# A change to a kernel

A Trainium2 kernel in raw Bass. Each change is traced through the code before it is run; then its result is given, and at the end why.

## The inputs

From the reference program:

~~~python
D_MODEL = 1024
BATCH = 1
SEQ = 256
DEPTH = 2
N_A_LAYERS = DEPTH // 2
N_B_LAYERS = DEPTH - N_A_LAYERS
RMS_EPS = 1e-6
RET_HEADS = D_MODEL // 256
RET_QK_DIM = D_MODEL // RET_HEADS
RET_V_DIM = 2 * D_MODEL // RET_HEADS
RET_IN_WIDTH = 6 * D_MODEL
RET_CHUNK = 128
RET_ROT_BASE = 10000.0
GN_EPS = 1e-6
ATT_HEADS = 16
ATT_HEAD_DIM = D_MODEL // ATT_HEADS
DIL_GROUPS = ((128, 1), (512, 4), (2048, 16))
N_GROUPS = 3
ATT_BLOCK = 128
ROPE_THETA = 500000.0
ROPE_DIMS = ATT_HEAD_DIM // 4
Q_WIDTH = N_GROUPS * ATT_HEADS * ATT_HEAD_DIM
D_FF = 2816
CONV_WIDTH = 3
CTX_LEN = 256
GRID_W = 64
FN_GROUPS = 4
FN_GROUP_DIM = 128
FN_WIDTH = FN_GROUPS * FN_GROUP_DIM
DA_HEADS = 4
DA_HEAD_DIM = 64
DA_V_DIM = 2 * DA_HEAD_DIM
DA_QK_WIDTH = DA_HEADS * 2 * DA_HEAD_DIM
DA_V_WIDTH = DA_HEADS * DA_V_DIM
DA_Q_BLOCK = 128
NA_HEADS = 8
NA_HEAD_DIM = 64
NA_WIDTH = NA_HEADS * NA_HEAD_DIM
NA_ROWS = 8
NA_COLS = 16
NA_Q_BLOCK_W = 16
NA_K_BLOCK_W = 32
ROPE_THETA_2 = 10000.0
def setup_inputs(seed=0):
    out = dict(first_inputs(seed))
    for name, value in second_inputs(seed + 1).items():
        if name != "x":
            out[name + "_2"] = value
    return out
def setup_inputs(seed=0):
    import zlib
    import numpy as np
    out = dict(_drawn_inputs(seed))
    spreads = {}
    factors = {'ret_gn_gain': 2.711,
     'kv_norm': 3.669,
     'norm_ffn_post': 3.246,
     'ffn_conv_b': 3.187,
     'b_ada_2': 3.881,
     'g_mix_2': 8.0,
     'g_ffn_2': 8.0,
     'b_gate_2': 8.0,
     'lam_2': 8.0,
     'subln_g_2': 23.468,
     'rpb_2': 8.0,
     'conv_b_2': 8.0,
     'g_final_2': 8.172}
    for name, (base, spread) in spreads.items():
        noise = np.random.default_rng([zlib.crc32(name.encode()), seed]).standard_normal(out[name].shape)
        drawn = base * np.exp(spread * noise) if base else spread * noise
        out[name] = __import__('jax').numpy.asarray(drawn.astype(out[name].dtype))
    for name, factor in factors.items():
        out[name] = (out[name] * factor).astype(out[name].dtype)
    return out
~~~

## The kernel

This version passes the check below. Parts that the changes do not touch are left out, as marked.

~~~python
import math
from contextlib import ExitStack
import numpy as np
import concourse.bass as bass
from concourse import mybir
F32 = mybir.dt.float32
F32R = mybir.dt.float32r
ALU = mybir.AluOpType
ACT = mybir.ActivationFunctionType
AX = mybir.AxisListType
P = 128
TOK = 256
NT = TOK // P
D = 1024
KD = D // P
BANK = 512
N_BANKS = 8
UNIT = 2048
D_FF = 2816
FF_TILES = D_FF // P
FF_PAIRS = FF_TILES // 2
DEPTH = 2
RET_HEADS, RET_DK, RET_DV = 4, 256, 512
GROUPS, ATT_HEADS, HD = 3, 16, 64
# ... lines 25 to 28 left out
GRID_W, NA_ROWS, NA_COLS = 64, 8, 16
ROWS = TOK // GRID_W
RPB_H, RPB_R = (2 * NA_ROWS - 1) * (2 * NA_COLS - 1), 2 * NA_COLS - 1
# ... lines 32 to 39 left out
def unit_base():
    base, at = {}, 0
    for name, n in unit_counts():
        base[name] = at
        at += n
    return base, at
def column_map():
    at, where = 0, {}
# ... lines 48 to 83 left out
        out.append(np.concatenate([fn(ang), fn(ang)], axis=2).transpose(1, 0, 2).reshape(P, -1))
    return np.concatenate([x.astype(f) for x in out], axis=1)
# ... lines 86 to 103 left out
        out.append(np.concatenate(halves, axis=2).transpose(1, 0, 2).reshape(P, -1))
# ... lines 105 to 108 left out
    return np.concatenate([x.astype(f) for x in out], axis=1)
class Front:
    def __init__(self, name, sem, step=1):
        self.name, self.sem, self.step, self.count = name, sem, step, {}
# ... lines 113 to 119 stand in the diff
        if not self.counted:
            for event in events:
                self.count[event] = self.n
        return self.sem, self.step
# ... lines 124 to 126 left out
    def at(self, event):
        return self.sem, (self.count[event] if self.counted else self.count.get(event, 0))
    def last(self):
        return self.sem, self.n
    def wait_ge(self, sem, value):
        if self.reached.get(id(sem), 0) < value:
            self.reached[id(sem)] = value
            self.do.wait_ge(sem, value)
# ... lines 135 to 147 left out
        self.hi, self.lo = hi, lo
# ... lines 149 to 157 left out
class Kernel:
    SLOTS, AHEAD = 5, 3
    TAIL = 2
    def __init__(self, nc, ctx, dram):
        self.nc, self.dram = nc, dram
        def sb(name, width, dt=F32):
            return ctx.enter_context(nc.sbuf_tensor(name, [P, width], dt))
# ... lines 165 to 171 left out
        self.ring_lo, self.ring_raw = two_views("ring_lo", self.SLOTS * UNIT)
# ... lines 173 to 176 left out
        self.aT = Split(aT_hi[:, :].rearrange("p (k t) -> p k t", t=TOK),
                        sb("aT_lo", KD * TOK, F32R)[:, :].rearrange("p (k t) -> p k t", t=TOK))
        self.row = sb("gain_row", D)[:, :]
        self.tab_r, self.tab = two_views("tables", max(TAB1_W, TAB2_W))
        where, n_cols = column_map()
        self.col_at = where
# ... lines 183 to 196 stand in the diff
        self.psum = ctx.enter_context(nc.psum_tensor("acc", [P, N_BANKS, BANK], F32))
        self.pe, self.act, self.dve, self.pool = [Front(n, sem(f"{n}_done")) for n in ("pe", "act", "dve", "pool")]
        self.sp = Front("sp", sem("sp_done"))
        self.w_hi, self.w_lo = sem("weight_hi_rounded"), sem("weight_lo_rounded")
        self.unit_in = [sem(f"unit_in_{i}") for i in range(self.SLOTS)]
# ... lines 202 to 208 stand in the diff
        return self.arena_r[:, offset:offset + width]
    def at(self, offset, width):
        return self.arena[:, offset:offset + width]
# ... lines 212 to 214 left out
    def col(self, name, i, n=1):
        a = self.col_at[name] + i
        return self.cols[:, a:a + n]
    def small(self, key, n=1):
        if key not in self.smalls:
# ... lines 220 to 225 left out
    def slot(self, i):
        s = i % self.SLOTS
# ... lines 228 to 233 stand in the diff
        b, n = self.place[key]
        if n == 1:
            return self.psum[:, b, :]
        return self.psum[:, b:b + 2, :].rearrange("p b n -> p (b n)")
def pe_bank(K, pe, key, n=1, bank=None):
    free = K.free_banks
    if bank is None:
        if n == 1:
            bank = free[0]
        else:
            bank = min((b for b in range(0, N_BANKS, 2) if b in free and b + 1 in free),
                       key=lambda b: max(free.index(b), free.index(b + 1)))
        for b in range(bank, bank + n):
            free.remove(b)
    K.place[key] = (bank, n)
    for b in range(bank, bank + n):
        before = ("free", K.tenant.get(b))
        if before in K.act.count:
            pe.wait_ge(*K.act.at(before))
        if before in K.dve.count:
            pe.wait_ge(*K.dve.at(before))
        K.tenant[b] = key
    return K.ps(key)
def give_bank(K, key):
    b, n = K.place[key]
    K.free_banks += [x for x in range(b, b + n) if x not in K.kept]
# ... lines 260 to 263 left out
    K.kept = banks
def sp_weights(K, sp):
    for i, unit in enumerate(K.order):
        if i >= K.SLOTS:
            sp.wait_ge(*K.pe.at(("unit", i - K.SLOTS)))
        sp.do.dma_start(K.ring_raw[:, K.slot(i)], K.dram["weights"][unit]).then_inc(K.unit_in[i % K.SLOTS], 16)
# ... lines 270 to 285 stand in the diff
        while act.rounded < min(act.units + (K.AHEAD if ahead is None else ahead), len(K.order)):
            act_round(K, act)
def dve_unit(K, dve, n=1, ahead=None):
    for _ in range(n):
        dve.units += 1
        while dve.rounded < min(dve.units + (K.AHEAD if ahead is None else ahead), len(K.order)):
# ... lines 292 to 301 stand in the diff
    pe.do.matmul(out, a.hi, b.lo, start=False, stop=False)
    end = pe.do.matmul(out, a.lo, b.hi, start=False, stop=stop)
    if events:
        end.then_inc(*pe.mark(*events))
def pe_project(K, pe, s, x, n_k, chunks, ready, behind=None, early=False, between=None, banks=(None, None)):
    for c, units in enumerate(chunks):
        keys = [(s, c, t) for t in range(NT)]
        out = [pe_bank(K, pe, key, 1, bank) for key, bank in zip(keys, banks)]
        for u, unit in enumerate(units):
            i, w = pe_unit(K, pe, unit)
            k_here = min(4, n_k - 4 * u)
            for k in range(k_here):
                kk = 4 * u + k
# ... lines 315 to 328 left out
        for key in keys:
            give_bank(K, key)
def pe_wide(K, pe, s, x, n_k, base, ready, behind=None):
# ... lines 332 to 357 left out
        key = (s, "T", n)
        ps = pe_bank(K, pe, key)
# ... lines 360 to 370 left out
def act_turn(K, act, s, n_k, out, free=(), scale=None, shift=None):
    for x in free:
        act.wait_ge(*x)
    for n, k0 in enumerate(range(0, n_k, 2)):
        key, hi = (s, "T", n), pair(out.hi, k0)
        act.wait_ge(*K.pe.at(("full", key)))
        ps = K.ps(key)
        if shift is not None:
            full = K.at(2048 + (n % 2) * 2 * TOK, 2 * TOK)
            if n % 2:
                act.wait_ge(*K.dve.at((s, "full", n)))
            else:
                if n >= 2:
                    act.wait_ge(*K.dve.at((s, "lo", n - 2)))
                act.do.activation(full[:, HALVES[0]], ps[:, HALVES[0]], ACT.Identity, bias=shift(k0),
                                  scale=scale(k0)).then_inc(*act.mark())
                act.do.activation(full[:, HALVES[1]], ps[:, HALVES[1]], ACT.Identity, bias=shift(k0 + 1),
                                  scale=scale(k0 + 1)).then_inc(*act.mark((s, "full", n), ("free", key)))
                act.wait_ge(*act.last())
            act.do.activation(hi, full, ACT.Copy).then_inc(*act.mark((s, "hi", n)))
        elif scale is not None:
            act.do.activation(hi[:, HALVES[0]], ps[:, HALVES[0]], ACT.Copy, scale=scale(k0)).then_inc(*act.mark())
            act.do.activation(hi[:, HALVES[1]], ps[:, HALVES[1]], ACT.Copy,
                              scale=scale(k0 + 1)).then_inc(*act.mark((s, "hi", n)))
        else:
            act.do.activation(hi, ps, ACT.Copy).then_inc(*act.mark((s, "hi", n)))
def dve_turn(K, dve, s, n_k, out, free=(), scale=None, shift=None):
    for x in free:
        dve.wait_ge(*x)
    for n, k0 in enumerate(range(0, n_k, 2)):
        key, hi, lo = (s, "T", n), pair(out.hi, k0), pair(out.lo, k0)
        ps = K.ps(key) if key in K.place else None
        if shift is not None:
            full = K.at(2048 + (n % 2) * 2 * TOK, 2 * TOK)
            if n % 2:
                dve.wait_ge(*K.pe.at(("full", key)))
                if n >= 2:
                    dve.wait_ge(*K.act.at((s, "hi", n - 2)))
                    dve.wait_ge(*dve.at((s, "lo", n - 2)))
                dve.do.tensor_scalar(full[:, HALVES[0]], ps[:, HALVES[0]], scale(k0), shift(k0), ALU.mult,
                                     ALU.add).then_inc(*dve.mark())
                dve.do.tensor_scalar(full[:, HALVES[1]], ps[:, HALVES[1]], scale(k0 + 1), shift(k0 + 1), ALU.mult,
                                     ALU.add).then_inc(*dve.mark((s, "full", n), ("free", key)))
                dve.wait_ge(*dve.last())
            dve.wait_ge(*K.act.at((s, "hi", n)))
            dve.do.tensor_tensor(lo, full, hi.bitcast(F32), ALU.subtract).then_inc(*dve.mark((s, "lo", n)))
        elif scale is not None:
            dve.wait_ge(*K.act.at((s, "hi", n)))
            dve.do.scalar_tensor_tensor(lo[:, HALVES[0]], ps[:, HALVES[0]], scale(k0), hi[:, HALVES[0]].bitcast(F32), ALU.mult,
                                        ALU.subtract).then_inc(*dve.mark())
            dve.do.scalar_tensor_tensor(lo[:, HALVES[1]], ps[:, HALVES[1]], scale(k0 + 1), hi[:, HALVES[1]].bitcast(F32),
                                        ALU.mult, ALU.subtract).then_inc(*dve.mark((s, "lo", n), ("free", key)))
        else:
            dve.wait_ge(*K.act.at((s, "hi", n)))
            dve.do.tensor_tensor(lo, ps, hi.bitcast(F32), ALU.subtract).then_inc(*dve.mark((s, "lo", n), ("free", key)))
EPSILONS = (D * EPS, EPS, P * SUBLN_EPS)
def dve_root(K, dve, key, n=1):
# ... lines 428 to 431 left out
def act_root(K, act, key, total, eps, ready):
    n = total.shape[1]
    act.wait_ge(*K.pool.at("epsilons"))
    act.wait_ge(*ready)
    act.do.activation(K.small((key, "root"), n), total, ACT.Sqrt,
                      bias=K.eps[:, EPSILONS.index(eps):EPSILONS.index(eps) + 1]).then_inc(*act.mark((key, "root")))
def act_warm(K, act, function):
    act.wait_ge(*K.act.at("ident"))
    act.do.activation(K.small(("warm", act.warms)), K.ident[:, 0:1], function).then_inc(*act.mark())
# ... lines 441 to 454 stand in the diff
        for x in ready[t]:
            dve.wait_ge(*x)
        dve.do.tensor_scalar(xn[:, t, :], src[:, t, :], r, math.sqrt(D), ALU.mult, ALU.mult).then_inc(*dve.mark((s, "xn", t)))
# ... lines 458 to 466 left out
def pe_norm_turn(K, pe, s, n_s=None):
# ... lines 468 to 471 left out
def everyone(K, event):
    return [K.pe.at(event), K.act.at(event), K.dve.at(event), K.pool.at(event)]
# ... lines 474 to 573 stand in the diff
    sums = K.small((s, "sums", t), 2)
    for c in range(2):
        key = (s, "w", t, c)
# ... lines 577 to 580 left out
    act.do.activation(K.small((s, "total", t)), sums[:, 0:1], ACT.Identity, bias=sums[:, 1:2]).then_inc(*act.mark((s, "total", t)))
    act_root(K, act, (s, "post", t), K.small((s, "total", t)), D * EPS, act.last())
def dve_add_normed(K, dve, s, t, scratch):
# ... lines 584 to 586 left out
    for c in range(2):
        key, y = (s, "w", t, c), scratch[:, D + c * BANK:D + (c + 1) * BANK]
        xo = K.x[:, t, c * BANK:(c + 1) * BANK]
        dve.do.scalar_tensor_tensor(y, K.ps(key), r, K.row[:, c * BANK:(c + 1) * BANK], ALU.mult,
                                    ALU.mult).then_inc(*dve.mark(("free", key)))
        dve.wait_ge(*dve.last())
        dve.do.scalar_tensor_tensor(xo, y, math.sqrt(D), xo, ALU.mult, ALU.add).then_inc(*dve.mark((s, "x", t)))
def x_ready(K, s):
    return [[K.dve.at((s, "x", t))] for t in range(NT)]
def wide_keys(s, t):
    return [(s, "w", t, c) for c in range(2)]
def pe_close_own(K, pe, s, n, x, n_k, base, ready, behind=None):
    pe_wide(K, pe, s, x, n_k, base, ready, behind)
# ... lines 600 to 607 stand in the diff
    act_unit(K, act, 2)
# ... lines 609 to 612 left out
def dve_wide_units(K, dve, s, n_k, behind=None):
    dve_unit(K, dve, 2)
    dve_tail(K, dve)
    if behind:
# ... lines 617 to 631 stand in the diff
    return K.split_at(ACT_HI, ACT_LO, FF_TILES)
# ... lines 633 to 636 left out
def pe_ffn_up(K, pe, s, base, ready, behind):
    for j in range(FF_PAIRS):
        keys = [(s, "up", j, side) for side in range(2)]
        out = [pe_bank(K, pe, key) for key in keys]
        for u in range(2):
            i, w = pe_unit(K, pe, base + 2 * j + u)
            for k in range(4):
                kk = 4 * u + k
# ... lines 645 to 653 left out
        for key in keys:
# ... lines 655 to 662 left out
        cb, _ = ff_buffers(K, j)
# ... lines 664 to 685 left out
        cb, _ = ff_buffers(K, j)
# ... lines 687 to 700 left out
def dve_gate(K, dve, s, j, n_conv):
# ... lines 702 to 709 left out
    else:
        key = (s, "up", j, 1)
        dve.wait_ge(*K.pe.at(("full", key)))
        dve.do.tensor_tensor(fb, cb[:, 0:BANK], K.ps(key), ALU.mult).then_inc(*dve.mark((s, "gated", j), ("free", key)))
    halves = act_halves(K)
    dve.wait_ge(*K.act.at((s, "hi", j)))
    dve.do.tensor_tensor(pair(halves.lo, 2 * j), fb, pair(halves.hi, 2 * j).bitcast(F32),
                         ALU.subtract).then_inc(*dve.mark((s, "lo", j)))
def down_ready(K, s):
    return lambda k: K.dve.at((s, "lo", k // 2))
# ... lines 720 to 726 stand in the diff
    pe.here((s, "start"))
# ... lines 728 to 739 left out
def pe_close_other(K, pe, s, n, x, n_k, base, ready, behind=None):
    def before():
        pe_tail(K, pe)
        if behind:
            behind()
        pe.here((s, "begin"))
    pe_wide(K, pe, s, x, n_k, base, ready, before)
    for key in wide_keys(s, 0):
        give_bank(K, key)
    if n:
        pe_norm_turn(K, pe, n)
    for key in wide_keys(s, 1):
        give_bank(K, key)
# ... lines 753 to 757 left out
    bias, weight = conv1(K, l)
# ... lines 759 to 778 left out
    _, weight = conv1(K, l)
# ... lines 780 to 802 left out
def act_close_other(K, act, s, n, n_k, follow, add, behind=None):
    def before():
        if behind:
            behind()
        act.here((s, "begin"))
        if n:
            act_norm(K, act, n, follow.src, follow.ready(K), everyone(K, (s, "begin")))
    act_wide_units(K, act, s, n_k, before)
    add(0)
    if n:
        act_turn(K, act, n, KD, K.aT, turn_free(K, s) + follow.columns(K), follow.scale(K), follow.shift(K))
    add(1)
def dve_close_other(K, dve, s, n, n_k, follow, add, behind=None):
# ... lines 816 to 828 left out
        self.src, self.l, self.s, self.part, self.ready = (K.hc if s else K.x), l, s, part, ready
    def columns(self, K):
        return [K.dve.at(("mod", self.l, self.part)), K.dve.at(("mod", self.l, self.part + 1))]
    def scale(self, K):
        return lambda k: K.mod[:, self.l, 8 * (self.part + 1) + k, self.s:self.s + 1]
    def shift(self, K):
        return lambda k: K.mod[:, self.l, 8 * self.part + k, self.s:self.s + 1]
# ... lines 836 to 848 left out
    ps = pe_bank(K, pe, key)
    pe.wait_ge(*ready)
    for k in range(4):
        ins = pe.do.transpose(ps[:, k * P:(k + 1) * P], src[:, k * P:(k + 1) * P], K.ident)
    ins.then_inc(*pe.mark(("full", key)))
    give_bank(K, key)
def act_flip_chunk(K, act, key, dst, event, scale=1.0):
# ... lines 856 to 859 left out
    base, _ = unit_base()
# ... lines 861 to 870 left out
        key = (s, "scores", h)
        ps = pe_bank(K, pe, key)
# ... lines 873 to 907 left out
    def last():
        pe_tail(K, pe)
        turn_z(3)
# ... lines 911 to 931 left out
    free = [K.pe.at(("full", (s, "values", RET_HEADS - 1, NT - 1)))]
# ... lines 933 to 973 left out
                dve.do.tensor_tensor(by_tile(tb), by_tile(K.ps(key)), cs[1], ALU.mult).then_inc(*dve.mark(("free", key)))
# ... lines 975 to 978 left out
        key = (s, "scores", h)
# ... lines 980 to 985 left out
        key = (s, "values", h, t)
# ... lines 987 to 1001 left out
    free = [K.pe.at(("full", (s, "values", RET_HEADS - 1, NT - 1)))]
# ... lines 1003 to 1048 left out
    at = DIL_MASK + (dil_width(0) if t else 0)
# ... lines 1050 to 1052 left out
def pe_dilated(K, pe, a, n):
    base, _ = unit_base()
# ... lines 1055 to 1066 left out
        flips("k", c)
    def project_v(c):
# ... lines 1069 to 1075 stand in the diff
    flips("k", 6)
    def scores(i):
# ... lines 1078 to 1080 left out
        ps = [pe_bank(K, pe, key, 2 if t else 1) for key in keys]
        pe.wait_ge(*K.act.at((s, "k", 5, 1)))
        for g in range(GROUPS):
            for x in range(2):
                rows = slice(HD * x, HD * (x + 1))
                ins = pe.do.matmul(ps[x][:, g * nk:(g + 1) * nk], qT[rows, 8 * g + p, t * P:(t + 1) * P], kT[rows, 8 * g + p, 0:nk],
# ... lines 1087 to 1089 left out
        for key in keys:
            give_bank(K, key)
    def turn(i):
        t = DIL_ITEMS[i][1]
        for x in range(2):
# ... lines 1095 to 1097 left out
            for j in range(GROUPS * (t + 1)):
                ins = pe.do.transpose(ps[:, j * P:(j + 1) * P], dil_e(K, i, x)[:, j * P:(j + 1) * P], K.ident)
# ... lines 1100 to 1103 left out
        key = (s, "o", p // 2)
        ps = pe_bank(K, pe, key) if i % 4 == 0 else K.ps(key)
        c0 = TOK * (p % 2) + t * P
        pe.wait_ge(*K.act.at((s, "v", DIL_V_CHUNKS[2 + 3 * (p // 4)], 1)))
        count = GROUPS * (t + 1)
# ... lines 1109 to 1131 left out
def act_dilated(K, act, a, n, follow):
# ... lines 1133 to 1148 left out
    def values(c):
        for t in range(NT):
            key = ((s, "v", c), 0, t)
            act.wait_ge(*K.pe.at(("full", key)))
            act.do.activation(v[:, t, c * BANK:(c + 1) * BANK], K.ps(key), ACT.Copy).then_inc(*act.mark(("free", key), (s, "v", c, t)))
    for c in range(6):
        act_unit(K, act, 2)
# ... lines 1156 to 1162 stand in the diff
        flips("k", c, kT, 1.0)
        copies("k", c)
# ... lines 1165 to 1168 left out
    def weights(i):
        den, low = K.small((s, "den", i), 2), K.small((s, "low", i), 2)
# ... lines 1171 to 1203 left out
def dve_dilated(K, dve, a, n, follow):
    s = "dil"
    dve.here((s, "start"))
    def rotate(name, c):
        for t in range(NT):
# ... lines 1209 to 1220 left out
            dve.do.tensor_tensor(tb, head, cs[1], ALU.mult).then_inc(*dve.mark(("free", key)))
            dve.wait_ge(*dve.last())
            dve.do.tensor_tensor(o[:, :, 0:hf], ta[:, :, 0:hf], tb[:, :, hf:2 * hf], ALU.subtract).then_inc(*dve.mark())
            dve.do.tensor_tensor(o[:, :, hf:2 * hf], ta[:, :, hf:2 * hf], tb[:, :, 0:hf],
                                 ALU.add).then_inc(*dve.mark((s, name, "rot", c, t)))
    dve.wait_for_all(K, (s, "start"))
    for c in range(6):
        dve_unit(K, dve, 2)
# ... lines 1229 to 1235 stand in the diff
        rotate("k", c)
    dve_unit(K, dve, 2)
    def lows(i):
        low = K.small((s, "low", i), 2)
# ... lines 1240 to 1255 left out
    def output(i):
        if i % 4 == 3:
            q = DIL_ITEMS[i][0] // 2
            hi, lo = dil_out(K, q)
# ... lines 1260 to 1328 left out
    def near_e(self, K, i, x=None):
        w = self.width
        both = K.row if i % 4 == 3 else K.at(1024 * (i % 4), 1024)
# ... lines 1332 to 1335 left out
        at = TAB2_W + h * RPB_SPAN
# ... lines 1337 to 1346 left out
    base, _ = unit_base()
# ... lines 1348 to 1353 left out
        key = (s, "dft", g)
        ps = pe_bank(K, pe, key)
# ... lines 1356 to 1365 left out
        key = (s, "dft2", g)
        ps = pe_bank(K, pe, key)
# ... lines 1368 to 1374 left out
    s, n_kt, last = A.s, A.width // P, len(A.items)
# ... lines 1376 to 1378 left out
        ps = [pe_bank(K, pe, key) for key in keys]
        pe.wait_ge(*K.act.at((s, "q", 1)))
        for j, (kk, _) in enumerate(A.keys):
# ... lines 1382 to 1387 left out
        for key in keys:
            give_bank(K, key)
    def turn(n):
        key = (s, "turn", n)
        ps = pe_bank(K, pe, key)
# ... lines 1393 to 1399 left out
        key = (s, "o", t)
        ps = pe_bank(K, pe, key, 1, O_BANKS[t]) if h == 0 else K.ps(key)
# ... lines 1402 to 1414 left out
    s, last = A.s, len(A.items)
# ... lines 1416 to 1424 left out
        n, key = i - 2, (s, "turn", i - 2)
# ... lines 1426 to 1428 left out
        act.do.activation(A.pT(K, n), K.ps(key)[:, 0:A.width], ACT.Copy).then_inc(*act.mark(("free", key), (s, "pT", n)))
def dve_diff_step(K, dve, A, i):
    s, last = A.s, len(A.items)
# ... lines 1432 to 1449 left out
        key, o, sq = (s, "o", t), A.out(K, t), K.at(DA_SQUARES + 512 * t, BANK)
        dve.wait_ge(*K.pe.at((s, "values", n)))
        dve.do.tensor_copy(o, K.ps(key)).then_inc(*dve.mark(("free", key)))
# ... lines 1453 to 1476 left out
    s, n_kt, w, last = A.s, A.width // P, A.width, len(A.items)
    def turn(n):
        key = (s, "turn", n)
        ps = pe_bank(K, pe, key, 2 * w // BANK)
# ... lines 1481 to 1489 left out
        key = (s, "o", p // 2)
        ps = pe_bank(K, pe, key, 1, O_BANKS[p // 2]) if (t, p % 2) == (0, 0) else K.ps(key)
# ... lines 1492 to 1503 left out
        key = (s, "scores", n)
        ps = pe_bank(K, pe, key, 2)
        pe.wait_ge(*K.act.at((s, "q", 1)))
        for j, (kk, _) in enumerate(A.keys):
# ... lines 1508 to 1522 left out
    s, w, last = A.s, A.width, len(A.items)
    if 0 <= i - 2 < last:
        key = (s, "turn", i - 2)
        act.wait_ge(*K.pe.at(("full", key)))
        act.do.activation(A.near_e(K, i - 2), K.ps(key)[:, 0:2 * w], ACT.Copy).then_inc(*act.mark(("free", key), (s, "pT", i - 2)))
# ... lines 1528 to 1533 left out
        key, low = (s, "scores", i), K.small((s, "low", i), 2)
# ... lines 1535 to 1544 left out
    s, w, last = A.s, A.width, len(A.items)
# ... lines 1546 to 1556 left out
        hi, lo = near_out(K, q)
# ... lines 1558 to 1562 left out
        key, low = (s, "scores", i), K.small((s, "low", i), 2)
# ... lines 1564 to 1574 left out
                dve.do.tensor_reduce(low[:, x:x + 1], ps, AX.X, ALU.min).then_inc(*dve.mark((s, "low", i, x)))
# ... lines 1576 to 1684 left out
def dve_add_gated(K, dve, s, row, res, t, free):
# ... lines 1686 to 1688 left out
    for c in range(2):
# ... lines 1690 to 1692 left out
        dve.do.tensor_tensor(y, K.ps(key), K.row[:, c * BANK:(c + 1) * BANK], ALU.mult).then_inc(*dve.mark(("free", key)))
        dve.wait_ge(*dve.last())
        dve.do.tensor_tensor(xo, xo, y, ALU.add).then_inc(*dve.mark((s, "x", t)))
# ... lines 1696 to 1702 stand in the diff
    pe.here((s, "start"))
    ready = lo_ready(K, a)
# ... lines 1705 to 1786 left out
    if (l, ctx) == (DEPTH - 1, 0):
        def last():
            pe_tail(K, pe)
            turn_acc(1)
        pe_close_own(K, pe, s, n, x, KD, base[f"out_{l}"], merged, last)
    else:
# ... lines 1793 to 1799 stand in the diff
    return lambda k: K.dve.at((((s, ("diff", "near")[br - 1]), "out"), "lo", k // 2))
def act_mix(K, act, l, ctx, n, follow):
# ... lines 1802 to 1893 left out
        act_modulation(K, act, *part)
# ... lines 1895 to 1901 stand in the diff
    s, only_kv = mix_tag(l, ctx), ctx and l == DEPTH - 1
# ... lines 1903 to 1926 left out
    for g in range(4):
        hi, lo = branch(K, 0).hi[:, g, :], branch(K, 0).lo[:, g, :]
# ... lines 1929 to 1995 left out
    add = lambda t: dve_add_gated(K, dve, s, row, res, t, everyone(K, (s, "merged")) if t == 0 else [dve.at((s, "x", 0))])
    if (l, ctx) == (DEPTH - 1, 0):
# ... lines 1998 to 2004 stand in the diff
    s, only_kv = mix_tag(l, ctx), ctx and l == DEPTH - 1
    pool.here((s, "start"))
    if not only_kv:
        _, near = kinds(K, s, ctx, l)
# ... lines 2009 to 2014 left out
        for j in range(2):
            for br in range(3):
# ... lines 2017 to 2019 left out
                pool.do.dma_start(K.at(BIAS + 512 * (step % 2), 512), row.unsqueeze(0).to_broadcast([P, BANK])).then_inc(
# ... lines 2021 to 2026 left out
def ffn2_tag(l, ctx):
# ... lines 2028 to 2033 stand in the diff
    pe.here((s, "start"))
    def behind(j):
        pe_tail(K, pe)
        if j == 0:
            pe_modulation(K, pe, l, 5)
# ... lines 2039 to 2049 stand in the diff
    bias, weight = conv2(K, l)
    def behind(j):
        if j == 0:
            act_modulation(K, act, l, 5)
# ... lines 2054 to 2064 stand in the diff
    _, weight = conv2(K, l)
    def behind(j):
        dve_tail(K, dve)
        if j == 0:
# ... lines 2069 to 2081 stand in the diff
    pool_gate_ones(K, pool, l, 5, ctx)
    for event in ("down", "begin", "low"):
# ... lines 2084 to 2141 left out
def act_program(K, act):
# ... lines 2143 to 2168 left out
    for t in range(NT):
        act.wait_ge(*K.dve.at(("ffn2_1_lat", "x", t)))
# ... lines 2171 to 2173 left out
def dve_program(K, dve):
    f = follows(K)
    dve_norm(K, dve, "n_ret", K.x, [[K.dma["x0"].at("x0")], [K.dma["x1"].at("x1")]], [])
# ... lines 2177 to 2183 stand in the diff
    dve.here("block2")
    dve_ffn1(K, dve, 1, "n_mix_0_ctx", f["ffn1_1"])
# ... lines 2186 to 2194 left out
    for t in range(NT):
# ... lines 2196 to 2199 left out
        dve.do.tensor_scalar(r_d, r, math.sqrt(D), None, ALU.mult).then_inc(*dve.mark())
        dve.wait_ge(*dve.last())
        dve.wait_ge(*K.dma["row"].at("g_final"))
        dve.do.scalar_tensor_tensor(y, K.x[:, t, :], r_d, K.row, ALU.mult, ALU.mult).then_inc(*dve.mark(("y", t)))
def pool_program(K, pool):
    pool.do.memset(K.ident_plain, 0.0).then_inc(*pool.mark())
    pool.wait_ge(*pool.last())
    pool.do.affine_select(out=K.ident_plain, in_=K.ident_plain, compare_op=ALU.not_equal, fill=1.0, base=0, pattern=[[-1, P]],
# ... lines 2208 to 2213 stand in the diff
    pool_ffn1(K, pool, 0)
    pool_dilated(K, pool)
# ... lines 2216 to 2240 left out
def build(nc, dram, out):
    with ExitStack() as ctx:
# ... lines 2243 to 2255 left out
        def _(e):
# ... lines 2257 to 2259 left out
        def _(e):
# ... lines 2261 to 2263 left out
        def _(e):
# ... lines 2265 to 2267 left out
        def _(e):
# ... lines 2269 to 2271 left out
        def _(e):
            K.pool.do = e
            pool_program(K, K.pool)
def pack_k4(w):
    K, N = w.shape
    kt = K // P
    per = min(4, kt)
    a = w.reshape(kt // per, per, P, N // BANK, BANK)
    return np.ascontiguousarray(a.transpose(3, 0, 2, 1, 4)).reshape(-1, P, UNIT)
# ... lines 2281 to 2286 stand in the diff
def as_cols(v):
    return np.ascontiguousarray(v.reshape(-1, P).T)
def kernel(**inputs):
# ... lines 2290 to 2292 left out
    packed = {
        "ret_in": pack_k4(a["ret_w_in"][0]), "ret_out": pack_k2(a["ret_w_out"][0]),
        "kv": pack_k4(a["att_w_kv"]), "q": pack_k4(a["att_w_q"][0]), "o": pack_k2(a["att_w_o"][0]),
    }
# ... lines 2297 to 2303 stand in the diff
        packed[f"up2_{l}"] = pack_up(a["w_up_2"][l])
        packed[f"down2_{l}"] = pack_k2(a["w_down_2"][l])
# ... lines 2306 to 2309 left out
    cond = np.stack([a["c_2"][0], a["c_ctx_2"]]).reshape(2, KD, P).transpose(2, 1, 0).reshape(P, 16)
# ... lines 2311 to 2321 left out
    dram = {k[3:]: nc.dram_tensor(k, v.shape, F32, kind="ExternalInput").ap() for k, v in arrays.items()}
# ... lines 2323 to 2326 left out
~~~

## The check

Each version is built for the chip and then run in the instruction-level simulator with its race detector on. The run must end, and the outputs must be finite and agree with the reference within bounds. A version can fail by a data race, a semaphore race, a deadlock, NaN or inf, wrong values, a read of memory that it has not written, or a refusal by the build. The simulator fills memory that was never written with NaN and refuses most reads of bytes that still belong to an earlier tile.

## Change 1, to the kernel above

~~~diff
--- before.py
+++ after.py
@@ -113,7 +113,7 @@
         self.counted = False
     def begin(self, do):
         self.do, self.n, self.reached = do, 0, {}
-        self.units = self.rounded = self.chunks = 0
+        self.units = self.rounded = self.fills = 0
         self.tail = None
     def mark(self, *events):
         self.n += self.step
@@ -183,14 +183,11 @@
         self.cols = sb("columns", n_cols)
         self.ident_r, self.ident_plain = [x[:, :] for x in two_views("ident", P)]
         self.ident = self.ident_r.bitcast(F32)
-        self.dens = sb("exp_sums", 32)[:, :]
         self.sums = sb("square_sums", NT * DA_HEADS)[:, :]
         self.keep_cols = sb("lambda_cols", 16)
         self.cond = sb("cond", 16)[:, :]
-        self.cond_r = sb("cond_halves", 32, F32R)[:, :].rearrange("p (k s) -> p k s", s=4)
-        self.cond_rows = sb("cond_rows", BANK)[0:4, :]
+        self.cond_rows = sb("cond_rows", BANK)[:, :]
         self.eps = sb("epsilons", 4)
-        self.cond_add = sb("cond_add", 2)[0:4, :]
         self.mod = sb("mod_cols", DEPTH * 48 * 2)[:, :].rearrange("p (l m s) -> p l m s", l=DEPTH, s=2)
         self.stat = sb("stats", 128)
         self.arena_r, self.arena = two_views("arena", 18432)
@@ -202,7 +199,7 @@
         self.dma = {n: Front(n, sem(f"in_{n}"), 16) for n in ("x0", "x1", "hc", "cols", "tab", "tab2", "row", "rpb", "bias0",
                                                              "bias1", "lam", "out")}
         self.place, self.smalls, self.small_at = {}, {}, 0
-        self.order = []
+        self.order, self.roundings = [], [0]
     def begin(self):
         self.free_banks, self.tenant, self.kept = list(range(N_BANKS)), {}, ()
     def at_r(self, offset, width):
@@ -228,6 +225,11 @@
         return slice(s * UNIT, (s + 1) * UNIT)
     def unit_tile(self, i):
         return Split(self.ring_hi[:, self.slot(i)], self.ring_lo[:, self.slot(i)])
+    def raw(self, i):
+        base, _ = unit_base()
+        return self.order[i] >= base["ada_0"] and self.order[i] < base["ada_1"] + KD * ADA_GROUPS
+    def rounding(self, i):
+        return self.roundings[i + 1]
     def landed(self, i):
         return self.unit_in[i % self.SLOTS], 16 * (i // self.SLOTS + 1)
     def ps(self, key):
@@ -270,16 +272,20 @@
 def act_round(K, act):
     i = act.rounded
     if i < len(K.order):
+        act.rounded += 1
+        if K.raw(i):
+            return
         act.wait_ge(*K.landed(i))
         act.do.activation(K.ring_hi[:, K.slot(i)], K.ring_raw[:, K.slot(i)], ACT.Copy).then_inc(K.w_hi, 1)
-        act.rounded += 1
 def dve_round(K, dve):
     i = dve.rounded
     if i < len(K.order):
-        dve.wait_ge(K.w_hi, i + 1)
+        dve.rounded += 1
+        if K.raw(i):
+            return
+        dve.wait_ge(K.w_hi, K.rounding(i))
         dve.do.tensor_tensor(K.ring_lo[:, K.slot(i)], K.ring_raw[:, K.slot(i)], K.ring_hi[:, K.slot(i)].bitcast(F32),
                              ALU.subtract).then_inc(K.w_lo, 1)
-        dve.rounded += 1
 def act_unit(K, act, n=1, ahead=None):
     for _ in range(n):
         act.units += 1
@@ -292,10 +298,14 @@
             dve_round(K, dve)
 def pe_unit(K, pe, unit):
     i = pe.units
+    pe.units += 1
     if not pe.counted:
         K.order.append(unit)
-    pe.units += 1
-    pe.wait_ge(K.w_lo, i + 1)
+        K.roundings.append(K.roundings[i] + (not K.raw(i)))
+    if K.raw(i):
+        pe.wait_ge(*K.landed(i))
+        return i, K.ring_raw[:, K.slot(i)]
+    pe.wait_ge(K.w_lo, K.rounding(i))
     return i, K.unit_tile(i)
 def pe_products(pe, out, a, b, start, stop, events=()):
     pe.do.matmul(out, a.hi, b.hi, start=start, stop=False)
@@ -441,14 +451,12 @@
     act.warms += 1
 def normed(K):
     return K.at(0, NT * D).rearrange("p (t d) -> p t d", t=NT)
-def dve_norm(K, dve, s, src, ready, free, rounds=0):
+def dve_norm(K, dve, s, src, ready, free):
     xn = normed(K)
     for x in list(ready[0]) + list(free):
         dve.wait_ge(*x)
     dve.do.tensor_tensor_reduce(out=xn[:, 0, :], in0=src[:, 0, :], in1=src[:, 0, :], scale=1.0, scalar=0.0, op0=ALU.mult,
                                 op1=ALU.add, accum_out=K.small((s, "total", 0))).then_inc(*dve.mark((s, "square", 0)))
-    for _ in range(rounds):
-        dve_round(K, dve)
     for t in range(NT):
         r = dve_root(K, dve, (s, t))
         dve.wait_ge(*dve.last())
@@ -474,100 +482,81 @@
 def pool_row(K, pool, s, src):
     pool.wait_for_all(K, (s, "start"))
     pool.do.dma_start(K.row, src.unsqueeze(0).to_broadcast([P, D])).then_inc(*K.dma["row"].mark((s, "row")))
+ADA_GROUPS = 3
 def act_cond(K, act):
     act.wait_ge(*K.dma["cols"].at("cols"))
-    act.do.activation(K.cond, K.col("cond", 0, 16), ACT.Silu).then_inc(*act.mark())
-    act.wait_ge(*act.last())
-    act.do.activation(K.cond_r[:, :, 0:2], K.cond.rearrange("p (k s) -> p k s", s=2), ACT.Copy).then_inc(*act.mark("cond_hi"))
-def dve_cond(K, dve):
-    hi, lo = K.cond_r[:, :, 0:2], K.cond_r[:, :, 2:4]
-    dve.wait_ge(*K.act.at("cond_hi"))
-    dve.do.tensor_tensor(lo, K.cond.rearrange("p (k s) -> p k s", s=2), hi.bitcast(F32),
-                         ALU.subtract).then_inc(*dve.mark("cond_lo"))
-    dve.wait_ge(*K.act.at("ident"))
-    dve.do.tensor_tensor(K.cond_add, K.ident[0:4, 0:2], K.ident[0:4, 2:4], ALU.add).then_inc(*dve.mark("cond_add"))
-ADA_CHUNKS = 12
+    act.do.activation(K.cond, K.col("cond", 0, 16), ACT.Silu).then_inc(*act.mark("cond"))
 def pe_fill(K, pe, count=1):
     base, _ = unit_base()
     for _ in range(count):
-        n = pe.chunks
-        if n == DEPTH * ADA_CHUNKS:
-            return
-        key = ("ada", n)
-        ps = pe_bank(K, pe, key)
-        pe.wait_ge(*K.dve.at("cond_lo"))
-        for u in range(2):
-            i, w = pe_unit(K, pe, base[f"ada_{n // ADA_CHUNKS}"] + 2 * (n % ADA_CHUNKS) + u)
-            for k in range(4):
-                kk = 4 * u + k
-                wk = w[:, k * BANK:(k + 1) * BANK]
-                pe.do.matmul(ps[0:4, :], K.cond_r[:, kk, :], wk.hi, start=kk == 0, stop=False)
-                ins = pe.do.matmul(ps[0:2, :], K.cond_r[:, kk, 0:2], wk.lo, start=False, stop=kk == KD - 1)
-            ins.then_inc(*pe.mark(("unit", i), *([("full", key)] if u else [])))
-        give_bank(K, key)
-        pe_tail(K, pe)
-        pe.tail = n
-        pe.chunks += 1
+        group, k = divmod(pe.fills, KD)
+        key = ("ada", group)
+        ps = K.ps(key) if k else pe_bank(K, pe, key)
+        pe.wait_ge(*K.act.at("cond"))
+        i, w = pe_unit(K, pe, base["ada_0"] + pe.fills)
+        for c in range(4):
+            ins = pe.do.matmul(ps[32 * c:32 * c + 2, :], K.cond[:, 2 * k:2 * k + 2], w[:, c * BANK:(c + 1) * BANK], start=k == 0,
+                               stop=k == KD - 1)
+        ins.then_inc(*pe.mark(("unit", i), *([("full", key)] if k == KD - 1 else [])))
+        pe.fills += 1
+        if k == KD - 1:
+            give_bank(K, key)
+            pe.tail = group
 def act_fill(K, act, count=1, ahead=None):
-    for _ in range(count):
-        if act.chunks == DEPTH * ADA_CHUNKS:
-            return
-        act_unit(K, act, 2, ahead)
-        act.chunks += 1
+    act_unit(K, act, count, ahead)
+    act.fills += count
 def dve_fill(K, dve, count=1, ahead=None):
     for _ in range(count):
-        n = dve.chunks
-        if n == DEPTH * ADA_CHUNKS:
-            return
-        dve_unit(K, dve, 2, ahead)
-        dve_tail(K, dve)
-        key = ("ada", n)
-        dve.wait_ge(*K.pe.at(("full", key)))
-        dve.do.tensor_copy(K.cond_rows, K.ps(key)[0:4, :]).then_inc(*dve.mark(("free", key), ("rows", n)))
-        dve.tail = n
-        dve.chunks += 1
+        group, k = divmod(dve.fills, KD)
+        dve_unit(K, dve, 1, ahead)
+        dve.fills += 1
+        if k == KD - 1:
+            key = ("ada", group)
+            dve.wait_ge(*K.pe.at(("full", key)))
+            dve.wait_ge(*K.pool.at("rows"))
+            for c in range(4):
+                dve.do.tensor_copy(K.cond_rows[32 * c:32 * c + 2, :], K.ps(key)[32 * c:32 * c + 2, :]).then_inc(
+                    *dve.mark(("free", key), ("rows", group)))
+            dve.tail = group
 def pe_tail(K, pe):
-    n, pe.tail = pe.tail, None
-    if n is None:
+    group, pe.tail = pe.tail, None
+    if group is None:
         return
-    key = ("ada_T", n)
+    key = ("ada_T", group)
     ps = pe_bank(K, pe, key)
-    pe.wait_ge(*K.dve.at("cond_add"))
-    pe.wait_ge(*K.dve.at(("rows", n)))
+    pe.wait_ge(*K.dve.at(("rows", group)))
+    both = K.ident.rearrange("p (c r) -> p c r", r=32)[:, :, 0:2]
     for j in range(4):
-        ins = pe.do.matmul(ps[:, 2 * j:2 * j + 2], K.cond_rows[:, j * P:(j + 1) * P], K.cond_add, start=True, stop=True)
+        ins = pe.do.matmul(ps[:, 8 * j:8 * j + 8], K.cond_rows[:, j * P:(j + 1) * P], both, start=True, stop=True)
     ins.then_inc(*pe.mark(("full", key)))
     give_bank(K, key)
 def dve_tail(K, dve):
-    n, dve.tail = dve.tail, None
-    if n is None:
+    group, dve.tail = dve.tail, None
+    if group is None:
         return
-    l, m = divmod(n, ADA_CHUNKS)
-    key, part = ("ada_T", n), m // 2
+    l, g = divmod(group, ADA_GROUPS)
+    key = ("ada_T", group)
+    d = K.mod[:, l, 16 * g:16 * g + 16, :]
     dve.wait_ge(*K.pe.at(("full", key)))
-    bias = K.col("b_ada", 48 * l + 4 * m, 4).unsqueeze(2).to_broadcast([P, 4, 2])
-    dve.do.tensor_tensor(K.mod[:, l, 4 * m:4 * m + 4, :], K.ps(key)[:, 0:8].rearrange("p (m s) -> p m s", s=2), bias,
-                         ALU.add).then_inc(*dve.mark(("free", key), ("mod", l, part)))
-    if m % 2 and part in (1, 4):
+    bias = K.col("b_ada", 48 * l + 16 * g, 16).rearrange("p (c j) -> p j c", j=4).unsqueeze(3).to_broadcast([P, 4, 4, 2])
+    dve.do.tensor_tensor(d.rearrange("p (c j) s -> p j c s", j=4), K.ps(key)[:, 0:32].rearrange("p (j c s) -> p j c s", c=4, s=2),
+                         bias, ALU.add).then_inc(*dve.mark(("free", key), ("mod", l, 2 * g), ("mod", l, 2 * g + 1)))
+    if g != 1:
+        part, name = (1, "g_mix") if g == 0 else (4, "g_ffn")
         dve.wait_ge(*dve.last())
         d = K.mod[:, l, 8 * part:8 * part + 8, :]
-        g = K.col("g_mix" if part == 1 else "g_ffn", 8 * l, 8).unsqueeze(2).to_broadcast([P, 8, 2])
-        dve.do.scalar_tensor_tensor(d, d, 1.0, g, ALU.add, ALU.mult).then_inc(*dve.mark(("mod", l, part)))
-def chunks_for(l, part):
-    return ADA_CHUNKS * l + 2 * part + 2
+        gain = K.col(name, 8 * l, 8).unsqueeze(2).to_broadcast([P, 8, 2])
+        dve.do.scalar_tensor_tensor(d, d, 1.0, gain, ALU.add, ALU.mult).then_inc(*dve.mark(("mod", l, part)))
+def fills_for(l, part):
+    return KD * (ADA_GROUPS * l + part // 2 + 1)
 def pe_modulation(K, pe, l, part):
+    pe_fill(K, pe, max(0, fills_for(l, part) - pe.fills))
     pe_tail(K, pe)
-    while pe.chunks < chunks_for(l, part):
-        pe_fill(K, pe)
-        pe_tail(K, pe)
 def act_modulation(K, act, l, part):
-    while act.chunks < chunks_for(l, part):
-        act_fill(K, act)
+    act_fill(K, act, max(0, fills_for(l, part) - act.fills))
 def dve_modulation(K, dve, l, part):
+    dve_fill(K, dve, max(0, fills_for(l, part) - dve.fills))
     dve_tail(K, dve)
-    while dve.chunks < chunks_for(l, part):
-        dve_fill(K, dve)
-        dve_tail(K, dve)
 def act_add_normed(K, act, s, t, scratch, free):
     for x in free:
         act.wait_ge(*x)
@@ -600,8 +589,9 @@
     for t in range(NT):
         for key in wide_keys(s, t):
             give_bank(K, key)
-    pe_fill(K, pe, 2)
+    pe_fill(K, pe, 4)
     pe_norm_turn(K, pe, n)
+    pe_tail(K, pe)
 def turn_free(K, s):
     return everyone(K, (s, "low")) + [K.pe.at(("full", (s, "w", NT - 1, 1)))]
 def act_wide_units(K, act, s, n_k, behind=None):
@@ -617,15 +607,15 @@
         behind()
     dve.here((s, "low"))
     dve_unit(K, dve, n_k // 2 - 2)
-def act_follow_own(K, act, s, n, src, scale, shift=None):
-    act_round(K, act)
+def act_follow_own(K, act, s, n, src, scale, shift=None, columns=()):
     act_norm(K, act, n, src, x_ready(K, s), everyone(K, (s, "low")))
-    act_fill(K, act, 2, 1)
-    act_turn(K, act, n, KD, K.aT, turn_free(K, s), scale, shift)
-def dve_follow_own(K, dve, s, n, src, scale, shift=None):
-    dve_norm(K, dve, n, src, x_ready(K, s), everyone(K, (s, "low")), 1)
-    dve_fill(K, dve, 2, 1)
-    dve_turn(K, dve, n, KD, K.aT, turn_free(K, s), scale, shift)
+    act_fill(K, act, 4, 1)
+    act_turn(K, act, n, KD, K.aT, turn_free(K, s) + list(columns), scale, shift)
+def dve_follow_own(K, dve, s, n, src, scale, shift=None, columns=()):
+    dve_norm(K, dve, n, src, x_ready(K, s), everyone(K, (s, "low")))
+    dve_fill(K, dve, 4, 1)
+    dve_tail(K, dve)
+    dve_turn(K, dve, n, KD, K.aT, turn_free(K, s) + list(columns), scale, shift)
 ACT_HI, ACT_LO = 4096, 4096 + FF_TILES * TOK
 FF_TMP = 4096 + 2 * FF_TILES * TOK
 def act_halves(K):
@@ -720,7 +710,7 @@
 ADD_SCRATCH = 16384
 CAUSAL_TAPS, CENTRED_TAPS = ((2, 0), (1, -1), (0, -2)), ((1, 0), (0, -1), (2, 1))
 def up1_fills(l):
-    return (3, 7, 9) if l == 0 else (3, 7)
+    return (1, 2, 3, 4, 6, 8) if l == 0 else (1, 2, 3, 4)
 def pe_ffn1(K, pe, l, a, n):
     base, _ = unit_base()
     s = f"ffn1_{l}"
@@ -1069,7 +1059,7 @@
         pe_project(K, pe, (s, "v", c), K.aT, KD, [[u_v + 2 * c, u_v + 2 * c + 1]], lo_ready(K, "dil_kv"))
     pe_project(K, pe, (s, "q"), K.aT, KD, [[u_q + 2 * c, u_q + 2 * c + 1] for c in range(6)], lo_ready(K, a), behind_q)
     pe_norm_turn(K, pe, a, "dil_kv")
-    pe_fill(K, pe)
+    pe_fill(K, pe, 2)
     flips("q", 6)
     pe_project(K, pe, (s, "k"), K.aT, KD, [[u_k + 2 * c, u_k + 2 * c + 1] for c in range(6)], lo_ready(K, "dil_kv"), behind_k)
     project_v(DIL_V_CHUNKS[0])
@@ -1156,7 +1146,7 @@
         flips("q", c, qT, -HD ** -0.5)
         copies("q", c)
     act_turn(K, act, "dil_kv", KD, K.aT, [K.pe.at(("full", ((s, "q"), 5, 1)))], lambda k: K.col("kv_norm", k))
-    act_fill(K, act, 1, 1)
+    act_fill(K, act, 2, 1)
     flips("q", 6, qT, -HD ** -0.5)
     for c in range(6):
         act_unit(K, act, 2)
@@ -1229,7 +1219,7 @@
         dve_tail(K, dve)
         rotate("q", c)
     dve_turn(K, dve, "dil_kv", KD, K.aT, [K.pe.at(("full", ((s, "q"), 5, 1)))], lambda k: K.col("kv_norm", k))
-    dve_fill(K, dve, 1, 1)
+    dve_fill(K, dve, 2, 1)
     for c in range(6):
         dve_unit(K, dve, 2)
         dve_tail(K, dve)
@@ -1696,7 +1686,7 @@
 def kinds(K, tag, ctx, l):
     return [Attention(K, tag, kind, ctx, l) for kind in ("diff", "near")]
 def merge_fill(l, j, br):
-    return l == 0 and (j == 0 or br == 0)
+    return l == 1 and 3 * j + br < 4
 def pe_mix(K, pe, l, ctx, a, n):
     base, _ = unit_base()
     s, only_kv = mix_tag(l, ctx), ctx and l == DEPTH - 1
@@ -1793,7 +1783,7 @@
         pe_close_other(K, pe, s, n, x, KD, base[f"out_{l}"], merged, lambda: turn_acc(1))
 def close_parts(s):
     return {"mix_0_ctx": [(0, 0), (0, 1)], "mix_0_lat": [(0, 3), (0, 4)], "ffn2_0_ctx": [(0, 3), (0, 4)],
-            "ffn2_0_lat": [(1, 0), (1, 1)], "mix_1_lat": [(1, 3), (1, 4)], "ffn2_1_lat": []}[s]
+            "ffn2_0_lat": [(1, 0), (1, 1)], "mix_1_lat": [(1, 3)], "ffn2_1_lat": []}[s]
 def branch_ready(K, s, br):
     if br == 0:
         return lambda k: K.dve.at((s, "fourier", k))
@@ -1895,7 +1885,7 @@
     if (l, ctx) == (DEPTH - 1, 0):
         act_wide_units(K, act, s, KD, lambda: turn_acc(1))
         act_warm(K, act, ACT.Sqrt)
-        act_follow_own(K, act, s, n, K.x, follow.scale(K), follow.shift(K))
+        act_follow_own(K, act, s, n, K.x, follow.scale(K), follow.shift(K), follow.columns(K))
     else:
         act_close_other(K, act, s, n, KD, follow, lambda t: None, lambda: turn_acc(1))
 def dve_mix(K, dve, l, ctx, n, follow):
@@ -1998,7 +1988,7 @@
         dve_wide_units(K, dve, s, KD, lambda: turn_acc(1))
         add(0)
         add(1)
-        dve_follow_own(K, dve, s, n, K.x, follow.scale(K), follow.shift(K))
+        dve_follow_own(K, dve, s, n, K.x, follow.scale(K), follow.shift(K), follow.columns(K))
     else:
         dve_close_other(K, dve, s, n, KD, follow, add, lambda: turn_acc(1))
 def pool_mix(K, pool, l, ctx):
@@ -2028,6 +2018,8 @@
     return f"ffn2_{l}_{'ctx' if ctx else 'lat'}"
 def conv2(K, l):
     return (lambda tile: K.col("conv2_b", 44 * l + tile)), (lambda k, tile: K.col("conv2_w", (3 * l + k) * 44 + tile))
+def up2_fill(l, j):
+    return l == 0 and 1 <= j <= 8
 def pe_ffn2(K, pe, l, ctx, a, n):
     base, _ = unit_base()
     s, row = ffn2_tag(l, ctx), gate_of(l, 5, ctx)
@@ -2039,11 +2031,13 @@
             pe.here((row, "begin"))
         if j == 1:
             pe_gate_row(K, pe, l, 5, ctx)
+        if up2_fill(l, j):
+            pe_fill(K, pe)
     pe_ffn_up(K, pe, s, base[f"up2_{l}"], lo_ready(K, a), behind)
     pe.here((s, "down"))
     for part in close_parts(s):
         pe_modulation(K, pe, *part)
-    pe_close_other(K, pe, s, n, act_halves(K), FF_TILES, base[f"down2_{l}"], down_ready(K, s), lambda: pe_fill(K, pe))
+    pe_close_other(K, pe, s, n, act_halves(K), FF_TILES, base[f"down2_{l}"], down_ready(K, s), None)
 def act_ffn2(K, act, l, ctx, n, follow):
     s, row = ffn2_tag(l, ctx), gate_of(l, 5, ctx)
     act.here((s, "start"))
@@ -2054,11 +2048,13 @@
             act.here((row, "begin"))
         if j == 1:
             act_gate_row(K, act, l, 5, ctx)
+        if up2_fill(l, j):
+            act_fill(K, act)
     act_ffn_up(K, act, s, 2, 1, bias, weight, ACT.Silu, behind)
     act.here((s, "down"))
     for part in close_parts(s):
         act_modulation(K, act, *part)
-    act_close_other(K, act, s, n, FF_TILES, follow, lambda t: None, lambda: act_fill(K, act))
+    act_close_other(K, act, s, n, FF_TILES, follow, lambda t: None, None)
 def dve_ffn2(K, dve, l, ctx, n, follow):
     s, row = ffn2_tag(l, ctx), gate_of(l, 5, ctx)
     dve.here((s, "start"))
@@ -2069,13 +2065,15 @@
             dve_modulation(K, dve, l, 5)
             dve.here((row, "begin"))
             dve_gate_diagonals(K, dve, l, 5, ctx)
+        if up2_fill(l, j):
+            dve_fill(K, dve)
     dve_ffn_up(K, dve, s, 2, CENTRED_TAPS[1:], weight, behind)
     dve.here((s, "down"))
     for part in close_parts(s):
         dve_modulation(K, dve, *part)
     dve_close_other(K, dve, s, n, FF_TILES, follow,
                     lambda t: dve_add_gated(K, dve, s, row, K.hc if ctx else K.x, t,
-                                            [dve.at((s, "x", 0))] if t else everyone(K, (s, "down"))), lambda: dve_fill(K, dve))
+                                            [dve.at((s, "x", 0))] if t else everyone(K, (s, "down"))), None)
 def pool_ffn2(K, pool, l, ctx):
     s = ffn2_tag(l, ctx)
     pool.here((s, "start"))
@@ -2177,7 +2175,6 @@
     dve_round(K, dve)
     dve.wait_ge(*K.dma["cols"].at("cols"))
     dve_turn(K, dve, "n_ret", KD, K.aT, [], lambda k: K.col("norm_mix_pre", k))
-    dve_cond(K, dve)
     dve_retention(K, dve, "n_ret", "n_ffn1_0", f["ret"])
     dve_ffn1(K, dve, 0, "n_dil", f["ffn1_0"])
     dve_dilated(K, dve, "n_dil", "n_ffn1_1", f["dil"])
@@ -2208,6 +2205,7 @@
                           channel_multiplier=1).then_inc(*pool.mark("ident"))
     for i, value in enumerate(EPSILONS):
         pool.do.memset(K.eps[:, i:i + 1], value).then_inc(*pool.mark("epsilons"))
+    pool.do.memset(K.cond_rows, 0.0).then_inc(*pool.mark("rows"))
     pool.wait_ge(*K.landed(1))
     pool.do.dma_start(K.tab[:, 0:TAB1_W], K.dram["tab1"]).then_inc(*K.dma["tab"].mark("tab"))
     pool_retention(K, pool)
@@ -2281,6 +2279,8 @@
 def pack_k2(w):
     K, N = w.shape
     return np.ascontiguousarray(w.reshape(K // 256, 2, P, N).transpose(0, 2, 1, 3)).reshape(-1, P, UNIT)
+def pack_ada(w):
+    return np.ascontiguousarray(w.reshape(KD, P, ADA_GROUPS, UNIT).transpose(2, 0, 1, 3)).reshape(-1, P, UNIT)
 def pack_up(w):
     a = w.reshape(D, 2, FF_PAIRS, 256).transpose(0, 2, 1, 3).reshape(D, 2 * D_FF)
     return pack_k4(a)
@@ -2297,7 +2297,7 @@
     for l in range(DEPTH):
         packed[f"up1_{l}"] = pack_up(a["ffn_w_up"][l])
         packed[f"down1_{l}"] = pack_k2(a["ffn_w_down"][l])
-        packed[f"ada_{l}"] = pack_k4(a["w_ada_2"][l])
+        packed[f"ada_{l}"] = pack_ada(a["w_ada_2"][l])
         packed[f"in_{l}"] = pack_k4(a["w_in_2"][l])
         packed[f"branch_{l}"] = np.concatenate([pack_k4(a[n][l]) for n in ("w_a_2", "w_b_2", "w_c_2")])
         packed[f"out_{l}"] = pack_k2(a["w_out_2"][l])
~~~

### Trace

1. Hunks in order.
- `chunks` becomes `fills`. `dens`, `cond_r` and `cond_add` go. `cond_rows` becomes [128,512].
- `roundings`, `raw` and `rounding` are added. `act_round` and `dve_round` skip raw units, so `w_hi` and `w_lo` count only rounded ones.
- `pe_unit` waits on `landed` for raw units and returns `ring_raw`.
- `dve_norm` loses `rounds`. `dve_cond` goes.
- `pe_fill` handles one k-slice of a 2048-column group, with four outputs at partitions 0/32/64/96 of one bank held over 8 fills. The tails work per group.
- `up1_fills`, the dilated fill, `merge_fill`, `close_parts` and `up2_fill` reschedule. The closes of ffn2 lose their fill.
- Pool memsets `cond_rows`. `pack_ada` replaces `pack_k4`.

2. Rounding counts. `roundings` starts at [0], and `pe_unit` appends `roundings[i] + (not raw(i))` after `order.append(unit)`, so `raw(i)` has its entry. For units rounded, rounded, raw, raw, rounded the list is 0,1,2,2,2,3. `rounding(4)` is 3, and the fifth unit is the third increment of `w_hi`, then of `w_lo`. ACT and DVE skip the same indices because both call `K.raw(i)`. The counts agree.

3. Ring slots. Can a raw unit be overwritten while PE reads it? `sp.wait_ge(*K.pe.at(("unit", i - K.SLOTS)))` precedes each DMA, and the raw unit's last matmul carries `("unit", i)`. A later ACT write of `ring_hi` waits for `landed(i)`, hence for PE's unit i-5. In `unit_in`, the value 16*(i//5+1) belongs to one DMA in flight, since PE passed the previous landing before its unit mark. No mix of increments can meet it.

4. Raw matmul operands. `K.cond[:, 2*k:2*k+2]` is [128,2] fp32, and `w[:, c*512:(c+1)*512]` is [128,512] fp32, giving [2,512], one bank wide. The output starts 0/32/64/96 are legal column tiles. Does `start` for c=1 wipe c=0? The Trainium skill's PSUM page says that the flag clears the bank only on the quadrants written. Each c has its own quadrant, with one start at k=0. Later fills accumulate over set bits.

5. Values. `pack_ada` gives unit 8*group+k = rows k*128.. and columns 2048*group... `cond_rows[32c+s, j*128+m]` holds column c*512+j*128+m. The tail picks ident columns 32c+s, so ps index 8j+2c+s. `rearrange("p (j c s) -> p j c s", c=4, s=2)` matches that, and `d` uses tile 4c+j. The bias is viewed (c j) to (j c), broadcast over s. All are [128,4,4,2], three free dims each. The values are placed properly. Group 0 gives parts 0,1, group 1 gives 2,3, group 2 gives 4,5, and gains go to 1 and 4 after `dve.wait_ge(*dve.last())`.

6. Unwritten rows. The tail contracts 128 partitions, while DVE writes only eight. `pool.do.memset(K.cond_rows, 0.0)` covers the rest. DVE waits on `K.pool.at("rows")`, and PE waits on `("rows", group)`, marked at the last of four copies. Zero times ident adds nothing.

7. Reuse of `cond_rows`. `dve_fill` no longer calls the tail, so could a second group overwrite unread rows, or lose `pe.tail`? Visible fills, taking none in the unseen retention lines: retention close 4; ffn1_0 j=1,2,3,4 gives 8; j=6,8 gives 10; close 14; dilated 2 gives 16; close 20; ffn1_1 j=1..4 gives 24. ffn2_0 ctx j=1..8 gives 32, and lat gives 40. Merge of layer 1: 3j+br=0..3 gives 44; close 48. Each boundary is followed by at least 8 fills and by a tail: `dve_tail(K, dve)` in ffn2's `behind` at j=9, in the k loop of dilated, and in `dve_wide_units`. `dve_tail` waits for PE's `("full", ("ada_T", group))`, so the next copy comes after PE's read.

8. Needs met in time. `mix_1_lat` lists only (1,3), needing 8*(3+1+1)=40, already there. Its turn also reads part 4, group 5, which needs 48. The four close fills finish it, `dve_tail` runs before `dve_turn`, and ACT waits by `follow.columns(K)`. Part (0,5) needs 24 and (1,2) needs 40: both met. After 48, `max(0, ...)` keeps every fill at zero, so the dropped end test does no harm.

9. Deadlock at the close. PE runs fill 4, `pe_norm_turn`, `pe_tail`; DVE runs norm, fill, tail, turn. Does PE's turn need DVE's turn? It takes four banks of the rotating list, freed by earlier work such as the adds, all of which precedes DVE's tail. The tail's fifth bank is none of those four, since they are appended at the end. PE therefore reaches the tail matmuls. ACT with ahead=1 touches unit n+4 at most, whose landing needs PE unit n-1, the last wide one. No cycle.

10. The held bank. Between k=0 and k=7 the bank is out of `free_banks`, so ordinary `pe_bank` calls miss it. Calls with a fixed `bank` do not look at the list. `O_BANKS` attention of layer 0 runs at 24 fills and that of layer 1 at 40, both multiples of 8, with no open group. In the merge the group opens later and takes `free[0]`. In dilated, fill 16 closes the group before the two-bank scores. The lines around `K.kept` are left out, so no collision can be shown.

11. Removed waits. `dve_cond` took DVE's waits on `cond_hi` and `ident`. `cond_hi` has no reader now; PE waits on `K.act.at("cond")`. DVE later waits on many later ACT marks, which cover `ident`. Readers of `dens` do not appear in the printed lines; `weights` uses `K.small`.

12. One remaining question: `base["ada_0"] + pe.fills` runs to 47 and needs `ada_1` right after `ada_0`. Both layouts hold 24 units, so no count changes. `unit_counts` is left out, so adjacency is neither confirmed nor refuted.

13. Weighing. No printed line shows a fault. The riskiest new access is DVE's overwrite of `cond_rows` against PE's tail read, closed by `dve.wait_ge(*K.pe.at(("full", key)))` in `dve_tail`. Adjacency of the units and the kept banks remain unseen. The fill totals landing exactly on 8, 16, 24, 40 and 48 point to a consistent schedule. The forecast is a pass.

Verdict before the run: it passes the check (chance of passing: 77 in 100).

### Result

The version passed the check. It also gave the right result on a Trainium2 chip.

## Why change 1 passed

A near version read memory that it had not written, or went out of bounds:

~~~text
RuntimeError: Attempt to read data for sbuf tensor mod_cols (id: 25) accessed memory that's uninitialized
~~~

From that version to this one:

~~~diff
--- before.py
+++ after.py
@@ -608,13 +608,13 @@
     dve.here((s, "low"))
     dve_unit(K, dve, n_k // 2 - 2)
-def act_follow_own(K, act, s, n, src, scale, shift=None):
+def act_follow_own(K, act, s, n, src, scale, shift=None, columns=()):
     act_norm(K, act, n, src, x_ready(K, s), everyone(K, (s, "low")))
     act_fill(K, act, 4, 1)
-    act_turn(K, act, n, KD, K.aT, turn_free(K, s), scale, shift)
-def dve_follow_own(K, dve, s, n, src, scale, shift=None):
+    act_turn(K, act, n, KD, K.aT, turn_free(K, s) + list(columns), scale, shift)
+def dve_follow_own(K, dve, s, n, src, scale, shift=None, columns=()):
     dve_norm(K, dve, n, src, x_ready(K, s), everyone(K, (s, "low")))
     dve_fill(K, dve, 4, 1)
     dve_tail(K, dve)
-    dve_turn(K, dve, n, KD, K.aT, turn_free(K, s), scale, shift)
+    dve_turn(K, dve, n, KD, K.aT, turn_free(K, s) + list(columns), scale, shift)
 ACT_HI, ACT_LO = 4096, 4096 + FF_TILES * TOK
 FF_TMP = 4096 + 2 * FF_TILES * TOK
@@ -1886,5 +1886,5 @@
         act_wide_units(K, act, s, KD, lambda: turn_acc(1))
         act_warm(K, act, ACT.Sqrt)
-        act_follow_own(K, act, s, n, K.x, follow.scale(K), follow.shift(K))
+        act_follow_own(K, act, s, n, K.x, follow.scale(K), follow.shift(K), follow.columns(K))
     else:
         act_close_other(K, act, s, n, KD, follow, lambda t: None, lambda: turn_acc(1))
@@ -1989,5 +1989,5 @@
         add(0)
         add(1)
-        dve_follow_own(K, dve, s, n, K.x, follow.scale(K), follow.shift(K))
+        dve_follow_own(K, dve, s, n, K.x, follow.scale(K), follow.shift(K), follow.columns(K))
     else:
         dve_close_other(K, dve, s, n, KD, follow, add, lambda: turn_acc(1))
~~~

The weakest place is the close of `mix_1_lat`. `close_parts` now lists only `(1, 3)`, which needs 40 fills. The scale of `n`'s turn is part 4, in the last group, which needs 48. Merging reaches 44, and the four close fills complete it. `dve_tail` therefore writes those columns of `K.mod` during the close itself.

PE issues `pe_norm_turn` before `pe_tail`, so `("full", key)` of the turn says nothing about them, and `turn_free` covers only `"low"` and the wide product. What holds ACT back is `turn_free(K, s) + list(columns)`, with `columns` giving `("mod", l, 3)` and `("mod", l, 4)`. The gain step marks part 4 again, so the wait covers the final value.

The near version differs only in lacking these waits, and its run read uninitialized `mod_cols`. Likely the reader is ACT's `scale=scale(k0)` activation at n=0. DVE's n=1 `tensor_scalar` also lacked a wait on its own tail's last write.

The kernel before the change needed no such wait there: its list held `(1, 4)`, so `dve_modulation` finished part 4 before the wide product. The rule, from the code, is that a cross-engine read needs a wait that covers the write: on the write's mark, on a later mark of the writing engine, or on a mark that another engine makes after such a wait of its own. The Trainium skill also says that VectorE's order alone does not make a same-engine read-after-write safe.

The trace in hindsight. The forecast was right. Step 8 decided it: 48 fills needed, completed at the close, and "ACT waits by `follow.columns(K)`".

Step 7 is false in "Each boundary is followed by at least 8 fills": the boundary at 48 is followed by none. Nothing overwrites `cond_rows` afterwards, so its conclusion stands.

Step 13 names the `cond_rows` overwrite as riskiest; the near version broke at the `K.mod` read of step 8. Step 8 also did not say why PE's turn gives no cover: it precedes `pe_tail`. For DVE it rested on `dve_tail` running before `dve_turn`, which is order alone; the wait that `columns` adds to `dve_turn` is what covers that read.

Step 7 rested on unseen retention and ffn1 lines, step 9 on the mostly unprinted `pe_norm_turn`, step 10 on `K.kept`, step 12 on `unit_counts`. The pass, on the simulator and the chip, settles the adjacency of step 12 and shows no collision from step 10.

To carry over. When a change lets a table be finished later, inside the phase that reads it, check every reader for a wait on the table's last write, above all where the producer's PE step is issued after the one the reader already waits for.
